# A change to a kernel

A Trainium2 kernel in raw Bass. Each change is traced through the code before it is run; then its result is given, and at the end why.

## The inputs

From the reference program:

~~~python
D_MODEL = 1024
BATCH = 1
SEQ = 512
DEPTH = 1
CONV_DIM = 1024
CONV_WIDTH = 3
DIFF_HEADS = 8
DIFF_HEAD_DIM = 64
DIFF_V_DIM = 2 * DIFF_HEAD_DIM
Q_BLOCK = 128
N_BUCKETS = 32
MAX_DISTANCE = 128
MEM_LEN = 256
CROSS_HEADS = 4
CROSS_HEAD_DIM = D_MODEL // CROSS_HEADS
PEER_HEADS = 8
N_KEYS = 128
N_EXPERTS = N_KEYS * N_KEYS
PEER_TOPK = 16
PEER_DK = 256
PEER_DK_HALF = PEER_DK // 2
PEER_CHUNK = 128
IN_SPLITS = [CONV_DIM, CONV_DIM, CONV_DIM,
             DIFF_HEADS * 2 * DIFF_HEAD_DIM,
             DIFF_HEADS * 2 * DIFF_HEAD_DIM,
             DIFF_HEADS * DIFF_V_DIM,
             D_MODEL, D_MODEL]
IN_COLS = sum(IN_SPLITS)
NSA_HEADS = 8
NSA_KV_HEADS = 2
NSA_HEAD_DIM = 64
NSA_REP = NSA_HEADS // NSA_KV_HEADS
CMP_BLOCK = 32
CMP_STRIDE = 16
SEL_BLOCK = 64
N_SELECT = 16
WINDOW = 512
NSA_WIDTH = NSA_HEADS * NSA_HEAD_DIM
KV_WIDTH = NSA_KV_HEADS * NSA_HEAD_DIM
GMLP_WIDTH = 256
GMLP_GROUPS = 4
GMLP_CHUNK = 128
CONV_WIDTH_2 = 256
CONV_TAPS = 31
def setup_inputs(seed=0):
    out = dict(first_inputs(seed))
    for name, value in second_inputs(seed + 1).items():
        if name != "x":
            out[name + "_2"] = value
    return out
def setup_inputs(seed=0):
    import zlib
    import numpy as np
    out = dict(_drawn_inputs(seed))
    spreads = {}
    factors = {'lambda_q1': 4.923,
     'lambda_k2': 8.0,
     'subln_g': 4.867,
     'norm_cross_g': 8.0,
     'norm_mem_g': 8.0,
     'norm_ffn_g': 8.0,
     'w_pq': 4.078,
     'sub_keys': 4.082,
     'peer_u': 4.498,
     'peer_v': 4.038,
     'mix_norm_g_2': 3.239,
     'gmlp_ln_g_2': 8.0,
     'gmlp_ln_b_2': 8.0,
     'gmlp_bs_2': 8.0,
     'conv_dw_b_2': 3.485,
     'conv_ln_g_2': 6.006,
     'conv_ln_b_2': 7.772,
     'mix_out_g_2': 3.643,
     'xattn_norm_g_2': 8.0,
     'mem_norm_g_2': 8.0,
     'ffn_norm_g_2': 4.855,
     'ffn_dw_b_2': 5.0,
     'final_norm_g_2': 2.897}
    for name, (base, spread) in spreads.items():
        noise = np.random.default_rng([zlib.crc32(name.encode()), seed]).standard_normal(out[name].shape)
        drawn = base * np.exp(spread * noise) if base else spread * noise
        out[name] = __import__('jax').numpy.asarray(drawn.astype(out[name].dtype))
    for name, factor in factors.items():
        out[name] = (out[name] * factor).astype(out[name].dtype)
    return out
~~~

## The kernel

This version passes the check below. Parts that the changes do not touch are left out, as marked.

~~~python
from contextlib import ExitStack
import numpy as np
import concourse.bass as bass
from concourse import mybir
F32 = mybir.dt.float32
U32 = mybir.dt.uint32
I32 = mybir.dt.int32
ALU = mybir.AluOpType
ACT = mybir.ActivationFunctionType
AX = mybir.AxisListType
NEG = -1e30
LAM_INIT = 0.8 - 0.6
COLS = [("mix", 8), ("cross", 8), ("mem", 8), ("convw", 24), ("subln", 1), ("ffn", 8), ("mix2", 8), ("x2", 8),
        ("mem2", 8), ("ffn2", 8), ("out2", 8), ("dww", 62), ("dwb", 2), ("fdw", 132), ("fdb", 44),
        ("pe", 64), ("bs", 4)]
COL_AT = {}
_n = 0
for _name, _w in COLS:
    COL_AT[_name] = _n
    _n += _w
NCOL = _n
ROWS = [("ln1g", 256), ("ln1b", 256), ("ln2g", 256), ("ln2b", 256), ("lq1", 64), ("lk1", 64), ("lq2", 64), ("lk2", 64)]
ROW_AT = {}
# ... lines 24 to 27 left out
NROW = _n
class Engine:
    def __init__(self, sem):
        self.sem, self.n, self.todo = sem, 0, []
    def __call__(self, waits, fn, inc=True):
        self.todo.append((tuple(waits), fn, self.sem if inc else None, 1))
        self.n += inc
        return (self.sem, self.n)
    def dma(self, waits, fn, sem, value):
        self.todo.append((tuple(waits), fn, sem, 16))
        return (sem, value)
    def run(self, eng):
        seen = []
        for waits, fn, sem, by in self.todo:
            for s, v in waits:
                if v and not any(s is a and v <= b for a, b in seen):
                    seen = [(a, b) for a, b in seen if a is not s] + [(s, v)]
                    eng.wait_ge(s, v)
            ins = fn(eng)
            if sem is not None:
                ins.then_inc(sem, by)
def program(nc, I, out):
    ctx = ExitStack()
    with ctx:
        def sb(name, shape, dt=F32):
            return ctx.enter_context(nc.sbuf_tensor(name, shape, dt))
        def semaphore(name):
            return ctx.enter_context(nc.semaphore(name))
        X = sb("X", [128, 4, 1024])
        RING = sb("RING", [128, 2, 4096])
        BIGF = sb("BIG", [128, 8 * 4096])
        BIG = BIGF[:, :].rearrange("p (a b) -> p a b", b=4096)
        WS = sb("WS", [128, 4, 128])
# ... lines 61 to 67 left out
        WK = sb("WK", [128, 8, 512])
# ... lines 69 to 71 left out
        banks = [ctx.enter_context(nc.psum_tensor(f"ps{i}", [128, 512], F32)) for i in range(8)]
        scratch = nc.dram_tensor("bias_scratch", [8, 640], F32, kind="Internal")
        T = Engine(semaphore("s_pe"))
        A = Engine(semaphore("s_act"))
        V = Engine(semaphore("s_dve"))
        G = Engine(semaphore("s_pool"))
        S = Engine(semaphore("s_sp"))
        def marks():
            return [(e.sem, e.n) for e in (T, A, V, G)]
        def load(eng, name, dst, src, waits=()):
            s = semaphore("d_" + name)
            return eng.dma(waits, lambda e: e.dma_start(dst, src), s, 16)
        def reg(i, *shape):
            v = BIG[:, i, :]
            if len(shape) == 1:
                return v[:, 0:shape[0]]
            n = int(np.prod(shape))
            names = "abc"[:len(shape)]
            return v[:, 0:n].rearrange("p (" + " ".join(names) + ") -> p " + " ".join(names),
                                       **dict(zip(names, shape)))
        def col(name, i=0, n=1):
            return cols[:, COL_AT[name] + i:COL_AT[name] + i + n]
        def row(name):
            at = ROW_AT[name]
            return rows[:, at:at + dict(ROWS)[name]]
        read = [[] for _ in range(8)]
        turn = [0]
        def bank():
            b = turn[0] % 8
            turn[0] += 1
            w, read[b] = read[b], None
            assert w is not None
            return b, banks[b], w
        ring_sem = [semaphore(f"d_ring{i}") for i in range(2)]
# ... lines 106 to 108 left out
        def weights(src, n):
            k = ring_n[0]
            ring_n[0] += 1
            i = k % 2
            ring_fill[i] += 16
            tok = S.dma(ring_used[i], lambda e: e.dma_start(RING[:, i, 0:n], src), ring_sem[i], ring_fill[i])
            return i, tok
        def chunk(name, c):
            src = I[name][c]
            n = src.shape[1]
            i, tok = weights(src, n)
            return i, tok, RING[:, i, 0:n].rearrange("p (k m) -> p k m", k=8)
# ... lines 121 to 144 left out
        def rstd(src, nt, width, eps, o, waits):
            ss = small[:, o:o + nt]
            toks = []
            for i in range(nt):
                toks.append(A(waits + toks[-1:], lambda e, i=i: e.activation(
                    WK[:, 0:2, :].rearrange("p a b -> p (a b)")[:, 0:width], src(i), ACT.Square,
                    accum_out=small[:, o + i:o + i + 1])))
            t = V(toks, lambda e: e.tensor_scalar(ss, ss, 1.0 / width, eps, ALU.mult, ALU.add))
            t = V([t], lambda e: e.reciprocal(ss, ss))
            return A([t], lambda e: e.activation(ss, ss, ACT.Sqrt))
        def transposed(src, nt, nk, gname, dst, waits, extra=None):
# ... lines 156 to 175 left out
            return last[-2:]
        def norm_T(src, nt, gname, dst, tmp, waits, eps=1e-6, o=0, pool=True):
            t = rstd(lambda i: src[:, i, :], nt, 1024, eps, o, waits)
            toks = []
            for i in range(nt):
                if i % 2 or pool:
                    toks.append((V if i % 2 else G)([t], lambda e, i=i: e.tensor_scalar(
                        tmp[:, i, :], src[:, i, :], small[:, o + i:o + i + 1], None, ALU.mult)))
                else:
                    toks.append(A([t], lambda e, i=i: e.activation(
                        tmp[:, i, :], src[:, i, :], ACT.Copy, scale=small[:, o + i:o + i + 1])))
            return transposed(lambda t_, k: tmp[:, t_, k * 128:(k + 1) * 128], nt, 8,
                              lambda k: col(gname, k), lambda k: dst[:, k, 0:nt * 128], toks)
        def proj_T(name, chunks, src, ntok, waits, evac):
            for c in chunks:
                i, tw, w = chunk(name, c)
                for m in range(w.shape[2] // 128):
                    b, ps, rd = bank()
                    for k in range(8):
                        tok = T(rd + waits + [tw], lambda e, k=k, m=m, ps=ps, w=w: e.matmul(
                            ps[:, 0:ntok], w[:, k, m * 128:(m + 1) * 128], src[:, k, 0:ntok],
                            start=k == 0, stop=k == 7), inc=k == 7)
                    read[b] = evac(c * 4 + m, ps, tok)
                    yield 6.8 * ntok / 512
                ring_used[i] = (tok,)
        def proj_tok(name, chunks, src, nt, waits, evac):
            for c in chunks:
                i, tw, w = chunk(name, c)
                n = w.shape[2]
                for t in range(nt):
                    b, ps, rd = bank()
                    for k in range(8):
                        tok = T(rd + waits + [tw], lambda e, k=k, t=t, ps=ps, w=w: e.matmul(
                            ps[:, 0:n], src[:, k, t * 128:(t + 1) * 128], w[:, k, :],
                            start=k == 0, stop=k == 7), inc=k == 7)
                    read[b] = evac(c, t, ps, tok)
                    yield 6.8
                ring_used[i] = (tok,)
        def to(dst, scale=1.0, waits=(), toks=None):
            def evac(m, ps, tok):
                d = dst(m)
                n = d.shape[-1]
                if m % 2:
                    r = V([tok, *waits], lambda e: e.tensor_scalar(d, ps[:, 0:n], scale, None, ALU.mult))
                else:
                    r = A([tok, *waits], lambda e: e.activation(d, ps[:, 0:n], ACT.Copy, scale=scale))
                toks[m % 2] = r
                return [r]
            return evac
        def residual(toks):
            def evac(c, t, ps, tok):
                d = X[:, t, c * 512:(c + 1) * 512]
                r = V([tok], lambda e: e.tensor_tensor(d, ps[:, :], d, ALU.add))
                toks[0] = r
                return [r]
            return evac
        HT = reg(6, 8, 512)
        def run(gen):
            for _ in gen:
                pass
        def softmax_rows(ps, n, bias, L, o, waits, scale_max=None):
            t1 = V(waits, lambda e: e.tensor_tensor_reduce(
                out=L[:, 0:n], in0=ps, in1=bias, scale=1.0, scalar=-3e38, op0=ALU.add, op1=ALU.max,
                accum_out=small[:, o:o + 1]))
            t2 = V([t1], lambda e: e.tensor_scalar(small[:, o + 1:o + 2], small[:, o:o + 1], -1.0, None, ALU.mult))
            t3 = A([t2], lambda e: e.activation(L[:, 0:n], L[:, 0:n], ACT.Exp, bias=small[:, o + 1:o + 2],
                                                accum_out=small[:, o + 2:o + 3]))
            return t3, t1
        t_h = norm_T(X, 4, "mix", HT, reg(5, 4, 1024), [t_x])
        RA, RB, RC, RD, RE = (reg(i, 8, 512) for i in range(5))
# ... lines 246 to 253 left out
        s_sc = semaphore("d_scratch")
# ... lines 255 to 280 left out
        def on_cx(m, ps, tok):
            m -= 16
            t = V([tok] + tcc, lambda e: e.tensor_tensor(RA[:, m, :], ps[:, :], RA[:, m, :], ALU.mult))
            c = V([t, t_cols], lambda e: e.tensor_scalar(RB[:, m, :], RA[:, m, :], col("convw", 16 + m), None, ALU.mult))
            for j in (1, 2):
                c = V([c], lambda e, j=j: e.scalar_tensor_tensor(
                    out=RB[:, m, j:512], in0=RA[:, m, 0:512 - j], scalar=col("convw", 8 * (2 - j) + m),
                    in1=RB[:, m, j:512], op0=ALU.mult, op1=ALU.add))
            t_conv[m] = c
            return [t]
        run(proj_T("w_in", [4, 5], HT, 512, t_h, on_cx))
        t_y = [None]
        def on_cb(m, ps, tok):
            t_y[0] = V([tok, t_conv[m]], lambda e: e.tensor_tensor(RA[:, m, :], ps[:, :], RB[:, m, :], ALU.mult))
            return [t_y[0]]
# ... lines 296 to 300 left out
        def on_gc(m, ps, tok):
            m -= 48
            t = A([tok] + t_mg[0:1] * (m > 0), lambda e: e.activation(WK[:, 6 + m % 2, :], ps[:, :], ACT.Sigmoid))
            t_mg[0] = V([t] + tyc, lambda e: e.tensor_tensor(RB[:, m, :], RB[:, m, :], WK[:, 6 + m % 2, :], ALU.mult))
            return [t]
# ... lines 306 to 313 left out
        def on_v(c, t, ps, tok):
            return to(lambda m: Vt[:, t, (c - 10) * 512:(c - 9) * 512], toks=tv)(t, ps, tok)
        run(proj_tok("w_in", [10, 11], HT, 4, t_h, on_v))
        O = reg(5, 4, 1024)
# ... lines 318 to 321 left out
        def da_logits(u):
            h, qb = units[u]
            nk = (qb + 1) * 128
            r = []
            for c in range(2):
                b, ps, rd = bank()
                tok = T(rd + tq + tk, lambda e, c=c, ps=ps: e.matmul(
                    ps[:, 0:nk], RA[64 * c:64 * c + 64, h, qb * 128:(qb + 1) * 128],
                    RC[64 * c:64 * c + 64, h, 0:nk], start=True, stop=True))
                r.append((b, ps, tok))
            st[u] = r
        def da_soft(u):
# ... lines 334 to 338 left out
            for c in range(2):
                b, ps, tok = st[u][c]
                L = WK[:, 2 * par + c, :]
# ... lines 342 to 354 left out
        def da_trans(u):
            h, qb = units[u]
            par = u % 2
            b, ps, rd = bank()
            for k in range(qb + 1):
                tok = T(rd + [st[u]["p"]], lambda e, k=k: e.transpose(
                    ps[:, k * 128:(k + 1) * 128], WK[:, 2 * par, k * 128:(k + 1) * 128], ident[:, :]), inc=k == qb)
            w = [tok] + ([st[u - 2]["pv"]] if u >= 2 else [])
            r = A(w, lambda e: e.activation(WK[:, 4 + par, 0:(qb + 1) * 128], ps[:, 0:(qb + 1) * 128], ACT.Copy))
            read[b] = [r]
            st[u]["a"] = [tok, r]
            st[u]["t"] = r
        t_o = [None]
        def da_pv(u):
            h, qb = units[u]
            par = u % 2
            b, ps, rd = bank()
            for k in range(qb + 1):
                tok = T(rd + [st[u]["t"]] + tv, lambda e, k=k: e.matmul(
                    ps[:, 0:128], WK[:, 4 + par, k * 128:(k + 1) * 128], Vt[:, k, h * 128:(h + 1) * 128],
                    start=k == 0, stop=k == qb), inc=k == qb)
            st[u]["pv"] = tok
            t1 = V([tok] + free_hank, lambda e: e.tensor_copy(O[:, qb, h * 128:(h + 1) * 128], ps[:, 0:128]))
            t_o[0] = t1
            read[b] = [t1]
        n = len(units)
        for i in range(n + 3):
            if 1 <= i < n + 1:
# ... lines 383 to 391 left out
        for qb in range(4):
            for j in range(2):
                d = WK[:, 0, :]
                t = A([t_o[0]] + marks()[0:1] + sq[-1:], lambda e, qb=qb, j=j: e.activation(
                    WK[:, j, :], O[:, qb, j * 512:(j + 1) * 512], ACT.Square))
                t = V([t], lambda e, qb=qb, j=j: e.tensor_reduce(
                    out=ms[:, qb * 8 + 4 * j:qb * 8 + 4 * j + 4],
                    in_=WK[:, j, :].rearrange("p (h d) -> p h d", h=4), axis=AX.X, op=ALU.add))
                sq.append(t)
        t = V([sq[-1]], lambda e: e.tensor_scalar(ms, ms, 1.0 / 128, 1e-5, ALU.mult, ALU.add))
        t = V([t], lambda e: e.reciprocal(ms, ms))
# ... lines 403 to 410 left out
        def on_ga(m, ps, tok):
            m -= 56
            tga[0] = A([tok], lambda e: e.activation(RC[:, m, :], ps[:, :], ACT.Sigmoid))
            return [tga[0]]
        run(proj_T("w_in", [14, 15], HT, 512, t_h, on_ga))
        def on_ya(m, ps, tok):
            t = V([tok, tga[0]], lambda e: e.tensor_tensor(RC[:, m, :], ps[:, :], RC[:, m, :], ALU.mult))
            t_mg[0] = V([t, t_merge1], lambda e: e.tensor_tensor(RB[:, m, :], RB[:, m, :], RC[:, m, :], ALU.add))
            return [t]
        run(proj_T("w_attn_out", [0, 1], RA, 512, t_oT, on_ya))
        tx = [None]
        run(proj_tok("w_mix_out", [0, 1], RB, 4, [t_mg[0]], residual(tx)))
        NS = 5
        SLOT0 = 6400
        W0 = SLOT0 + 2048 * NS
        def at(o, *shape):
            n = int(np.prod(shape))
            v = BIGF[:, o:o + n]
            if len(shape) == 1:
                return v
            names = "abcd"[:len(shape)]
            return v.rearrange("p (" + " ".join(names) + ") -> p " + " ".join(names), **dict(zip(names, shape)))
        def half(h):
            return X[:, 2 * h:2 * h + 2, :]
        def residual_half(h, toks):
            def evac(c, t, ps, tok):
                d = X[:, 2 * h + t, c * 512:(c + 1) * 512]
                r = V([tok], lambda e: e.tensor_tensor(d, ps[:, :], d, ALU.add))
                toks[0] = r
                return [r]
            return evac
        def memory_kv(tag, memory, gm, wk_, wv_, base, M, MT, TMP, waits):
            KT, VT = at(base, 8, 256), at(base + 2048, 2, 1024)
            start = marks() + waits
            tm = load(A, "mem" + tag, M, memory.rearrange("a (t p) d -> p (a t) d", p=128), start)
            t_m = norm_T(M, 2, gm, MT, TMP, start + [tm], o=8, pool=False)
            kk, vv = [None, None], [None, None]
            yield from proj_T(wk_[0], wk_[1], MT, 256, t_m,
                              lambda m, ps, tok: to(lambda m_: KT[:, m_, :], toks=kk)(m - 4 * wk_[1][0], ps, tok))
            def on_vv(c, t, ps, tok):
                o = (c - wv_[1][0]) * 512
                return to(lambda m: VT[:, t, o:o + 512], toks=vv)(t, ps, tok)
            yield from proj_tok(wv_[0], wv_[1], MT, 2, t_m, on_vv)
            return KT, VT, kk, vv
        def cross(h2, gx, kv, wq, wo, HTh, QT, TMP, tx):
            KT, VT, kk, vv = kv
            t_h = norm_T(half(h2), 2, gx, HTh, TMP, marks() + tx, pool=False)
            qq = [None, None]
            start = marks()
            yield from proj_T(wq, [0, 1], HTh, 256, t_h, to(lambda m: QT[:, m, :], 1.0 / 16, start, qq))
            OT = HTh
            wk1 = marks()
            st = {}
            pend = {}
            def logits(u):
                h, qb = u // 2, u % 2
                b, ps, rd = bank()
                for j in range(2):
                    tok = T(rd + qq + kk, lambda e, j=j: e.matmul(
                        ps[:, 0:256], QT[:, 2 * h + j, qb * 128:(qb + 1) * 128], KT[:, 2 * h + j, :],
                        start=j == 0, stop=j == 1), inc=j == 1)
                st[u] = (b, ps, tok)
            def soft(u):
                b, ps, tok = st[u]
                L = WK[:, u % 3, 0:256]
                o = 80 + 4 * (u % 3)
                w = [st[u - 3]] if u >= 3 else wk1
                t1 = V([tok] + w, lambda e: e.tensor_reduce(out=small[:, o:o + 1], in_=ps[:, 0:256], axis=AX.X,
                                                            op=ALU.max, negate=True))
                t2 = A([t1] + w, lambda e: e.activation(L, ps[:, 0:256], ACT.Exp, bias=small[:, o:o + 1],
                                                        accum_out=small[:, o + 1:o + 2]))
                read[b] = [t2]
                t3 = V([t2], lambda e: e.reciprocal(small[:, o + 2:o + 3], small[:, o + 1:o + 2]))
                st[u] = V([t3], lambda e: e.tensor_scalar(L, L, small[:, o + 2:o + 3], None, ALU.mult))
            def trans(u):
                h, qb = u // 2, u % 2
                b, ps, rd = bank()
                for k in range(2):
                    tok = T(rd + [st[u]], lambda e, k=k: e.transpose(
                        ps[:, k * 128:(k + 1) * 128], WK[:, u % 3, k * 128:(k + 1) * 128], ident[:, :]), inc=k == 1)
                st[u] = tok
                buf = WK[:, 3 + 2 * (h % 2):5 + 2 * (h % 2), qb * 128:(qb + 1) * 128]
                w = [tok] + ([pend[h - 2]] if h >= 2 else wk1)
                r = A(w, lambda e: e.activation(buf, ps[:, 0:256].rearrange("p (a b) -> p a b", a=2), ACT.Copy))
# ... lines 495 to 498 left out
            def pv(h):
                for d in range(2):
                    b, ps, rd = bank()
                    for k in range(2):
                        tok = T(rd + vv + [pend[h]], lambda e, k=k, d=d, ps=ps: e.matmul(
                            ps[:, 0:256], VT[:, k, h * 256 + d * 128:h * 256 + (d + 1) * 128],
                            WK[:, 3 + 2 * (h % 2) + k, 0:256], start=k == 0, stop=k == 1), inc=k == 1)
                    read[b] = to(lambda m: OT[:, m, :], waits=[q_done], toks=oo)(2 * h + d, ps, tok)
                pend[h] = tok
            q_done = (T.sem, T.n)
            for i in range(11):
# ... lines 510 to 513 left out
                if 2 <= i < 10:
                    trans(i - 2)
                if i >= 4 and i % 2 == 0:
                    pv((i - 4) // 2)
                yield 4.0
            tx2 = [None]
            yield from proj_tok(wo, [0, 1], OT, 2, oo, residual_half(h2, tx2))
            return tx2
        lent_at = [4096]
        def part(n, dt=F32):
            lent_at[0] += n
            v = BIGF[:, lent_at[0] - n:lent_at[0]]
            return v if dt is F32 else v.bitcast(dt)
        IDX = part(512, I32).rearrange("p (t n) -> p t n", t=4)
        GS = part(512).rearrange("p (t n) -> p t n", t=4)
        v16 = part(256).rearrange("p (t n) -> p t n", t=16)
        i16 = part(256, U32).rearrange("p (t n) -> p t n", t=16)
        f16_ = part(256).rearrange("p (t n) -> p t n", t=16)
        ts = part(128).rearrange("p (t n) -> p t n", t=8)
        tc = part(128, U32).rearrange("p (t n) -> p t n", t=8)
        cu = part(128, U32)
        ids = part(64 * 2)
        assert lent_at[0] <= SLOT0
        cand = WK[:, 0:4, :].rearrange("p a b -> p (a b)").rearrange("p (h n) -> p h n", h=8)
        eq = WK[:, 4:8, :].rearrange("p a b -> p (a b)")
        cf = small[:, 352:480]
        dots = small[:, 480:488]
        acts = small[:, 488:496]
        def top16(src, vals, idx, n, waits):
            for hf in range(2):
                sl = slice(8 * hf, 8 * hf + 8)
                w = [V(waits, lambda e, i=i, sl=sl: e.max(out=vals(i)[:, sl], in_=src(i))) for i in range(n)]
                x = [V([w[i]], lambda e, i=i, sl=sl: e.max_index(out=idx(i)[:, sl], in_max=vals(i)[:, sl],
                                                                in_values=src(i))) for i in range(n)]
                if hf == 0:
                    m = [V([x[i]], lambda e, i=i, sl=sl: e.match_replace(
                        out=src(i), in_to_replace=vals(i)[:, sl], in_values=src(i), imm_value=-3.0e38))
                        for i in range(n)]
                    waits = [m[-1]]
                yield 0
            return x[-1]
        def choose(t_, SCt, waits):
            a = yield from top16(lambda i: SCt[:, i, :], lambda i: v16[:, i, :], lambda i: i16[:, i, :], 16, waits)
            v4 = v16.rearrange("p (h c) k -> p h c k", c=2)
            f4 = f16_.rearrange("p (h c) k -> p h c k", c=2)
            b_ = V([a], lambda e: e.tensor_copy(f16_, i16))
            c = V([a], lambda e: e.tensor_tensor(
                cand.rearrange("p h (i j) -> p h i j", i=16),
                v4[:, :, 0, :].unsqueeze(3).to_broadcast([128, 8, 16, 16]),
                v4[:, :, 1, :].unsqueeze(2).to_broadcast([128, 8, 16, 16]), ALU.add))
            yield 0
            c_ = yield from top16(lambda i: cand[:, i, :], lambda i: ts[:, i, :], lambda i: tc[:, i, :], 8, [c])
            tcf = tc.rearrange("p h k -> p (h k)")
            e3 = eq.rearrange("p (k i) -> p k i", i=16)
            idx_t = IDX[:, t_, :]
            d = c_
            for s in range(2):
                if s == 0:
                    d = V([d], lambda e: e.tensor_scalar(cu, tcf, 4, None, ALU.logical_shift_right))
                else:
                    d = V([d], lambda e: e.tensor_scalar(cu, tcf, 15, None, ALU.bitwise_and))
                d = V([d], lambda e: e.tensor_copy(cf, cu))
                d = V([d, t_iota], lambda e, e3=e3: e.tensor_tensor(
                    e3, iota16[:, :].unsqueeze(1).to_broadcast([128, 128, 16]),
                    cf.unsqueeze(2).to_broadcast([128, 128, 16]), ALU.is_equal))
                d = V([d, b_], lambda e, s=s: e.tensor_tensor(
                    eq.rearrange("p (h k i) -> p h k i", h=8, k=16), eq.rearrange("p (h k i) -> p h k i", h=8, k=16),
                    f4[:, :, s, :].unsqueeze(2).to_broadcast([128, 8, 16, 16]), ALU.mult))
                out_ = ids if s == 0 else cf
                d = V([d], lambda e, out_=out_, e3=e3: e.tensor_reduce(out=out_, in_=e3, axis=AX.X, op=ALU.add))
                yield 0
            ti = V([d], lambda e: e.scalar_tensor_tensor(out=idx_t, in0=ids, scalar=128.0, in1=cf,
                                                        op0=ALU.mult, op1=ALU.add))
            g3 = GS[:, t_, :].rearrange("p (h k) -> p h k", h=8)
            f = V([c_], lambda e: e.tensor_tensor(g3, ts, ts[:, :, 0:1].to_broadcast([128, 8, 16]), ALU.subtract))
            f = A([f], lambda e: e.activation(GS[:, t_, :], GS[:, t_, :], ACT.Exp))
            f = V([f], lambda e: e.tensor_reduce(out=small[:, 160:168], in_=g3, axis=AX.X, op=ALU.add))
            f = V([f], lambda e: e.reciprocal(small[:, 160:168], small[:, 160:168]))
            f = V([f], lambda e: e.tensor_tensor(g3, g3, small[:, 160:168].unsqueeze(2).to_broadcast([128, 8, 16]),
                                                ALU.mult))
            chosen[t_] = (ti, f)
            yield 0
        chosen = {}
        HFs = [at(0, 2, 1024), at(2048, 2, 1024)]
        t_hfs = [None, None]
        def experts(h2, HTh, QH, SC, tx):
            HF = HFs[h2]
            base = marks()
            t_h = norm_T(half(h2), 2, "ffn", HTh, HF, base + tx, pool=False)
            GB = WK[:, 6:8, :].rearrange("p a b -> p (a b)")
            t_fg = load(A, f"fg{h2}", GB, bass.AP(I["norm_ffn_g"].tensor, 0, [[0, 128], [1, 1024]]), base)
            pe_done = [(T.sem, T.n)]
            for i in range(2):
                t_hfs[h2] = V([t_fg] + pe_done, lambda e, i=i: e.tensor_tensor(HF[:, i, :], HF[:, i, :], GB, ALU.mult))
            ring_k, t_keys = weights(I["sub_keys"], 2048)
            KEYS = RING[:, ring_k, 0:2048].rearrange("p (a b) -> p a b", a=16)
            KEYS2 = WK[:, 2:6, :].rearrange("p a b -> p (a b)").rearrange("p (a b) -> p a b", a=16)
            t_keys = A([t_keys] + base, lambda e: e.activation(KEYS2, KEYS, ACT.Copy))
            ring_used[ring_k] = (t_keys,)
            sct = [None, None]
            qh_used = [base, base]
            for c in range(4):
                tt = [None, None]
                yield from proj_T("w_pq", [c], HTh, 256, t_h,
                                  lambda m, ps, tok, c=c, tt=tt: to(lambda m_: QH[:, c % 2, m_ % 4, :],
                                                                    waits=qh_used[c % 2], toks=tt)(m, ps, tok))
                for t_ in range(2):
                    b, ps, rd = bank()
                    for j in range(4):
                        tok = T(rd + tt + [t_keys], lambda e, j=j, t_=t_, c=c, ps=ps: e.matmul(
                            ps[:, j * 128:(j + 1) * 128], QH[:, c % 2, j, t_ * 128:(t_ + 1) * 128],
                            KEYS2[:, 4 * c + j, :], start=True, stop=True), inc=j == 3)
                    read[b] = to(lambda m, c=c: SC[:, m, 4 * c:4 * c + 4, :].rearrange("p a b -> p (a b)"),
                                 waits=base, toks=sct)(t_, ps, tok)
                    yield 0.9
                qh_used[c % 2] = [tok]
            return sct + [(T.sem, T.n)]
        slot = [BIGF[:, SLOT0 + 2048 * i:SLOT0 + 2048 * (i + 1)] for i in range(NS)]
        slot_sem = [semaphore(f"d_slot{i}") for i in range(NS)]
        slot_used = [[] for _ in range(NS)]
        count = [0]
        def gather(t_, c, ti):
            k = count[0]
            count[0] += 1
            i = k % NS
            return i, G.dma([ti] + list(slot_used[i]), lambda e: e.indirect_dma_start(
                out=slot[i], out_offset=None, in_=I["uv"],
                in_offset=bass.IndirectOffsetOnAxis(ap=IDX[:, t_, c:c + 1], axis=0)),
                slot_sem[i], 16 * (k // NS + 1))
        xw = {}
        group = [0]
        def accumulate(g):
            t_, i, tw, par = g
            xw[t_] = V([tw, xw[t_]], lambda e: e.scalar_tensor_tensor(
                out=X[:, t_, :], in0=slot[i][:, 1024:2048], scalar=acts[:, par:par + 1], in1=X[:, t_, :],
                op0=ALU.mult, op1=ALU.add))
            slot_used[i] = [xw[t_]]
        def peer(h2, tx):
            HF = HFs[h2]
            pending = []
            for t_ in (2 * h2, 2 * h2 + 1):
                xw[t_] = tx[0]
                for c in range(128):
                    while t_ not in chosen:
                        yield "wait"
                    ti, tg = chosen[t_]
                    par = group[0] % 8
                    group[0] += 1
                    i, td = gather(t_, c, ti)
                    u = slot[i][:, 0:1024]
                    td = V([td, t_hfs[h2]], lambda e, u=u, par=par, t_=t_: e.tensor_tensor_reduce(
                        out=u, in0=HF[:, t_ % 2, :], in1=u, scale=1.0, scalar=0.0,
                        op0=ALU.mult, op1=ALU.add, accum_out=dots[:, par:par + 1]))
                    ta = A([td], lambda e, par=par: e.activation(acts[:, par:par + 1], dots[:, par:par + 1], ACT.Gelu))
                    ta = A([ta, tg], lambda e, par=par, c=c, t_=t_: e.activation(
                        acts[:, par:par + 1], acts[:, par:par + 1], ACT.Copy, scale=GS[:, t_, c:c + 1]))
                    if pending:
                        accumulate(pending.pop())
                    pending.append((t_, i, ta, par))
                    yield 1
            accumulate(pending.pop())
        def weave(work, pg, each):
            tm = tp = 0.0
            live_m = live_p = True
            while live_m or live_p:
                if live_p and (tp <= tm or not live_m):
                    r = next(pg, None)
                    if r is None:
                        live_p = False
                    elif r == "wait":
                        tp = tm + 1e-6
                    else:
                        tp += each
                else:
                    r = next(work, None)
                    if r is None:
                        live_m = False
                    else:
                        tm += r
        start3 = marks()
        KV1, HT1, QT1 = W0 + 4096, at(W0 + 8192, 8, 256), at(W0 + 10240, 8, 256)
        SC0 = at(SLOT0 + 3 * 2048, 2, 16, 128)
        SC1 = at(W0 + 4096, 2, 16, 128)
        QH = at(W0 + 12288, 2, 4, 256)
        res = {}
        def first_a():
            res["kv1"] = yield from memory_kv("1", I["mem"], "mem", ("w_ckv", [0, 1]), ("w_ckv", [2, 3]), KV1,
                                              at(SLOT0, 2, 1024), at(SLOT0 + 2048, 8, 256),
                                              at(SLOT0 + 4096, 2, 1024), start3)
            res["x0"] = yield from cross(0, "cross", res["kv1"], "w_cq", "w_co", HT1, QT1, QT1.rearrange(
                "p a b -> p (a b)").rearrange("p (a b) -> p a b", a=2), tx)
            w = yield from experts(0, HT1, QH, SC0, res["x0"])
            base = marks()
            yield from choose(0, SC0[:, 0, :, :], w + base)
            for i in range(3):
                slot_used[i] = base
            res["w"] = w
        run(first_a())
        def second_kv():
            return memory_kv("2", I["mem_2"], "mem2", ("xk2", [0, 1]), ("xv2", [0, 1]), W0,
                             at(W0 + 8192, 2, 1024), at(W0 + 10240, 8, 256), at(W0 + 12288, 2, 1024), [])
        def first_b():
            yield from choose(1, SC0[:, 1, :, :], res["w"])
            x1 = yield from cross(1, "cross", res["kv1"], "w_cq", "w_co", HT1, QT1, QT1.rearrange(
                "p a b -> p (a b)").rearrange("p (a b) -> p a b", a=2), tx)
            res["x1"] = x1
            w = yield from experts(1, HT1, QH, SC1, x1)
            w = w + marks()
            for i in (2, 3):
                yield from choose(i, SC1[:, i - 2, :, :], w)
                yield 20.0
            res["kv2"] = yield from second_kv()
        def peer_a():
            g = peer(0, res["x0"])
            yield next(g)
            yield from g
        first = first_b()
        for _ in range(100):
            if 1 in chosen:
                break
            next(first)
        slot_used[3] = slot_used[4] = [chosen[1][0], chosen[1][1]] + marks()
        weave(first, peer_a(), 2.95)
        K0 = W0 + 4096
        KN = at(K0, 4, 512)
        ZH = at(K0 + 2048, 2, 512)
        VN = at(K0 + 3072, 4, 280)
        H1 = at(K0 + 4192, 2, 32)
        KC = at(K0 + 4256, 32)
        VC = at(K0 + 4288, 128)
        W2 = at(K0 + 4416, 2, 64)
        CARRY = at(K0 + 4544, 44, 2)
        L0 = K0 + 5120
        HTb = at(0, 8, 256)
        QN = at(L0, 4, 256)
        ZG = at(L0 + 1024, 2, 512)
        CV = at(L0 + 2048, 2, 256)
        ZT = at(L0 + 2560, 2, 256)
        Y = at(L0 + 3072, 2, 1024)
        YT = at(0, 8, 256)
        AF = at(L0, 22, 256)
        FG1 = at(L0 + 5632, 1024)
        s2 = {"peb": None}
        def row_norm(h, gname, dst, o, waits, tag, FG):
            t_f1 = load(A, "row" + tag, FG, bass.AP(I[gname].tensor, 0, [[0, 128], [1, 1024]]), waits)
            t = rstd(lambda i: X[:, 2 * h + i, :], 2, 1024, 1e-6, o, waits)
            ys = []
            for i in range(2):
                ys.append(V([t, t_f1], lambda e, i=i: e.scalar_tensor_tensor(
                    out=dst[:, i, :], in0=X[:, 2 * h + i, :], scalar=small[:, o + i:o + i + 1], in1=FG,
                    op0=ALU.mult, op1=ALU.mult)))
            return ys
        def layer_norm(src, dst, gname, bname, o, waits):
            t = V(waits, lambda e: e.bn_stats(out=small[:, o:o + 6], in_=src))
            t = V([t], lambda e: e.bn_aggr(out=small[:, o + 6:o + 8], in_=small[:, o:o + 6]))
            t = V([t], lambda e: e.tensor_scalar(small[:, o + 7:o + 8], small[:, o + 7:o + 8], 1e-6, None, ALU.add))
            t = V([t], lambda e: e.reciprocal(small[:, o + 7:o + 8], small[:, o + 7:o + 8]))
            t = A([t], lambda e: e.activation(small[:, o + 7:o + 8], small[:, o + 7:o + 8], ACT.Sqrt))
            t = V([t], lambda e: e.tensor_scalar(dst, src, small[:, o + 6:o + 7], small[:, o + 7:o + 8],
                                                ALU.subtract, ALU.mult))
            t = V([t, t_rows], lambda e: e.tensor_tensor(dst, dst, row(gname), ALU.mult))
            return V([t], lambda e: e.tensor_tensor(dst, dst, row(bname), ALU.add))
        def second(h, tx):
            o0 = 256 * h
            tk = slice(o0, o0 + 256)
            woven = h == 0
            base = marks() + tx
            ys = row_norm(h, "final_g1", half(h), 16, base, f"a{h}", FG1)
            base = marks()
            t_h = norm_T(half(h), 2, "mix2", HTb, Y, base + ys, pool=not woven)
            yield 3.0
            tqn, tkn, tvn = [None, None], [None, None], [None, None]
            yield from proj_T("w_in2a", [0], HTb, 256, t_h, to(lambda m: QN[:, m, :], 0.125, toks=tqn))
            yield from proj_T("w_in2b", [0], HTb, 256, t_h, to(lambda m: KN[:, m, tk], toks=tkn))
            yield from proj_tok("w_in2c", [0], HTb, 2, t_h,
                                lambda c, t, ps, tok: to(lambda m: VN[:, 2 * h + m, :], toks=tvn)(t, ps, tok))
            tzg = [None]
            def on_zg(c, t, ps, tok):
                tzg[0] = A([tok], lambda e: e.activation(ZG[:, t, :], ps[:, :], ACT.Gelu_apprx_tanh))
                return [tzg[0]]
            yield from proj_tok("w_in2d", [0], HTb, 2, t_h, on_zg)
            tzc = [None] * 4
            def on_zc(m, ps, tok):
                if m < 2:
                    r = A([tok], lambda e: e.activation(ZH[:, m, tk], ps[:, 0:256], ACT.Copy))
                    tzc[m] = r
                    return [r]
                r = A([tok], lambda e: e.activation(ZT[:, m - 2, :], ps[:, 0:256], ACT.Sigmoid))
                tzc[m - 2] = V([r, tzc[m - 2]], lambda e: e.tensor_tensor(
                    ZH[:, m - 2, tk], ZH[:, m - 2, tk], ZT[:, m - 2, :], ALU.mult))
                return [r]
            yield from proj_T("w_in2e", [0], HTb, 256, t_h, on_zc)
            GT = small[:, 192:240].rearrange("p (t n) -> p t n", t=2)
# ... lines 807 to 853 left out
            if h == 1:
                s_vc = semaphore("d_vc")
# ... lines 856 to 876 left out
            if h == 0:
                wide = WK[:, :, :].rearrange("p a b -> p (a b)")
                EP = wide[:, 0:1536].rearrange("p (a b) -> p a b", a=6)
                PT = wide[:, 1536:3072].rearrange("p (a b) -> p a b", a=6)
            else:
                EP, PT = at(SLOT0, 6, 512), at(SLOT0 + 3072, 6, 512)
            def nsa_logits(u):
                qb, r, g = units[u]
                nk = (qb + 1) * 128
                pr = slice(64 * g, 64 * g + 64)
                q = QN[pr, r, (qb % 2) * 128:(qb % 2 + 1) * 128]
                st[u]["l"] = []
                for K, nn in ((KN[pr, 2, 0:nk], nk), (KN[pr, 3, 0:nk], nk), (KC[pr, 0:ncmp], ncmp)):
                    b, ps, rd = bank()
                    tok = T(rd + tqn + tkn + tkc, lambda e, K=K, nn=nn, ps=ps: e.matmul(
                        ps[:, 0:nn], q, K, start=True, stop=True))
                    st[u]["l"].append((b, ps, tok))
            def nsa_soft(u):
# ... lines 895 to 908 left out
                L = EP[:, 3 * par + 2, :]
# ... lines 910 to 1044 left out
            def on_up(m, ps, tok):
# ... lines 1046 to 1069 left out
                return [y]
            yield from proj_T("w_up", list(range(11)), HTb, 256, t_h, on_up)
            pst = [bank() for _ in range(4)]
            for c in range(6):
# ... lines 1074 to 1076 left out
                for t_ in range(2):
                    for hh in range(2):
# ... lines 1079 to 1086 left out
                        if c == 5:
                            d = X[:, 2 * h + t_, hh * 512:(hh + 1) * 512]
                            tx = [V([tok], lambda e, ps=ps, d=d: e.tensor_tensor(d, ps[:, :], d, ALU.add))]
                            read[b] = tx
                        yield 0.85 * nk
                ring_used[i] = (tok,)
            OUT = at(L0, 2, 1024)
            ys = row_norm(h, "final_g", OUT, 0, marks() + tx, f"b{h}", FG1)
            for i in range(2):
                tok_out[0] = S.dma([ys[i]], lambda e, i=i: e.dma_start(
                    out[0, (2 * h + i) * 128:(2 * h + i + 1) * 128, :], OUT[:, i, :]), s_out, 16 * (2 * h + i + 1))
            s2["out"] = tok_out[0]
        VCs = [VC, at(SLOT0 + 6144, 128)]
        s_out = semaphore("d_out")
        tok_out = [None]
        def peer_b():
            yield from peer(1, res["x1"])
        weave(second(0, [xw[1]]), peer_b(), 3.5)
        run(second(1, [xw[3], s2["out"]]))
        block = ctx.enter_context(nc.Block())
        @block.sync
        def _(eng):
            S.run(eng)
            eng.wait_ge(s_out, 64)
            eng.wait_ge(s_sc, 16)
        @block.tensor
        def _(eng):
            T.run(eng)
        @block.scalar
        def _(eng):
            A.run(eng)
        @block.vector
        def _(eng):
            V.run(eng)
        @block.gpsimd
        def _(eng):
            G.run(eng)
def one_hot_buckets():
    dist = np.arange(512)
    nf = np.maximum(dist, 1).astype(np.float32)
    large = 16 + (np.log(nf / np.float32(16)) / np.float32(np.log(8.0)) * np.float32(16)).astype(np.int32)
    bucket = np.where(dist < 16, dist, np.minimum(large, 31))
    oh = np.zeros((32, 640), np.float32)
    oh[bucket[511 - np.arange(512)], np.arange(512)] = 1.0
    return oh
def kernel(**inputs):
    import concourse.bacc as bacc
    from concourse.bass_utils import run_bass_kernel_spmd
    a = {k: np.asarray(v) for k, v in inputs.items()}
    def chunks(w, width=512):
        k, n = w.shape
        return np.ascontiguousarray(
            w.reshape(k // 128, 128, n // width, width).transpose(2, 1, 0, 3)).reshape(n // width, 128, -1)
    def c(v, n):
        return np.ascontiguousarray(v.reshape(n, 128).T)
# ... lines 1142 to 1144 left out
    for name, src in (("w_in", "w_in"), ("w_conv_out", "w_conv_out"), ("w_attn_out", "w_attn_out"),
                      ("w_mix_out", "w_mix_out"), ("w_cq", "w_cq"), ("w_ckv", "w_ckv"), ("w_co", "w_co"),
                      ("w_pq", "w_pq"), ("w_out2", "w_out_2"), ("xq2", "xattn_wq_2"), ("xk2", "xattn_wk_2"),
                      ("xv2", "xattn_wv_2"), ("xo2", "xattn_wo_2")):
# ... lines 1149 to 1164 left out
    w1 = a["cmp_w1_2"][0].reshape(2, 32, 64, 64).transpose(2, 0, 1, 3).reshape(64, 4096)
# ... lines 1166 to 1184 left out
    arrays, I = {}, {}
    for name, v in send.items():
        v = np.ascontiguousarray(v)
        arrays[f"in_{name}"] = v
        I[name] = nc.dram_tensor(f"in_{name}", v.shape, mybir.dt.from_np(v.dtype), kind="ExternalInput").ap()
    out = nc.dram_tensor("out_0", (1, 512, 1024), F32, kind="ExternalOutput").ap()
# ... lines 1191 to 1194 left out
~~~

## The check

Each version is built for the chip and then run in the instruction-level simulator with its race detector on. The run must end, and the outputs must be finite and agree with the reference within bounds. A version can fail by a data race, a semaphore race, a deadlock, NaN or inf, wrong values, a read of memory that it has not written, or a refusal by the build. The simulator fills memory that was never written with NaN and refuses most reads of bytes that still belong to an earlier tile.

## Change 1, to the kernel above

~~~diff
--- before.py
+++ after.py
@@ -421,6 +421,8 @@
         tx = [None]
         run(proj_tok("w_mix_out", [0, 1], RB, 4, [t_mg[0]], residual(tx)))
         NS = 5
+        EACH = 2.35
+        DBGT = []
         SLOT0 = 6400
         W0 = SLOT0 + 2048 * NS
         def at(o, *shape):
@@ -534,25 +536,30 @@
         cu = part(128, U32)
         ids = part(64 * 2)
         assert lent_at[0] <= SLOT0
-        cand = WK[:, 0:4, :].rearrange("p a b -> p (a b)").rearrange("p (h n) -> p h n", h=8)
-        eq = WK[:, 4:8, :].rearrange("p a b -> p (a b)")
+        scratch_wk = (WK[:, 0:4, :].rearrange("p a b -> p (a b)"), WK[:, 4:8, :].rearrange("p a b -> p (a b)"))
+        scratch_w0 = (at(W0, 2048), at(W0 + 2048, 2048))
         cf = small[:, 352:480]
         dots = small[:, 480:488]
         acts = small[:, 488:496]
         def top16(src, vals, idx, n, waits):
             for hf in range(2):
                 sl = slice(8 * hf, 8 * hf + 8)
-                w = [V(waits, lambda e, i=i, sl=sl: e.max(out=vals(i)[:, sl], in_=src(i))) for i in range(n)]
-                x = [V([w[i]], lambda e, i=i, sl=sl: e.max_index(out=idx(i)[:, sl], in_max=vals(i)[:, sl],
-                                                                in_values=src(i))) for i in range(n)]
+                x = []
+                for i in range(n):
+                    w = V(waits if i == 0 or hf else (), lambda e, i=i, sl=sl: e.max(out=vals(i)[:, sl], in_=src(i)))
+                    x.append(V([w], lambda e, i=i, sl=sl: e.max_index(out=idx(i)[:, sl], in_max=vals(i)[:, sl],
+                                                                      in_values=src(i))))
+                    if hf == 0:
+                        m = V([x[-1]], lambda e, i=i, sl=sl: e.match_replace(
+                            out=src(i), in_to_replace=vals(i)[:, sl], in_values=src(i), imm_value=-3.0e38))
+                    if i % 2:
+                        yield 4.0
                 if hf == 0:
-                    m = [V([x[i]], lambda e, i=i, sl=sl: e.match_replace(
-                        out=src(i), in_to_replace=vals(i)[:, sl], in_values=src(i), imm_value=-3.0e38))
-                        for i in range(n)]
-                    waits = [m[-1]]
-                yield 0
+                    waits = [m]
             return x[-1]
-        def choose(t_, SCt, waits):
+        def choose(t_, SCt, waits, room):
+            cand = room[0].rearrange("p (h n) -> p h n", h=8)
+            eq = room[1]
             a = yield from top16(lambda i: SCt[:, i, :], lambda i: v16[:, i, :], lambda i: i16[:, i, :], 16, waits)
             v4 = v16.rearrange("p (h c) k -> p h c k", c=2)
             f4 = f16_.rearrange("p (h c) k -> p h c k", c=2)
@@ -561,7 +568,7 @@
                 cand.rearrange("p h (i j) -> p h i j", i=16),
                 v4[:, :, 0, :].unsqueeze(3).to_broadcast([128, 8, 16, 16]),
                 v4[:, :, 1, :].unsqueeze(2).to_broadcast([128, 8, 16, 16]), ALU.add))
-            yield 0
+            yield 8.0
             c_ = yield from top16(lambda i: cand[:, i, :], lambda i: ts[:, i, :], lambda i: tc[:, i, :], 8, [c])
             tcf = tc.rearrange("p h k -> p (h k)")
             e3 = eq.rearrange("p (k i) -> p k i", i=16)
@@ -581,7 +588,7 @@
                     f4[:, :, s, :].unsqueeze(2).to_broadcast([128, 8, 16, 16]), ALU.mult))
                 out_ = ids if s == 0 else cf
                 d = V([d], lambda e, out_=out_, e3=e3: e.tensor_reduce(out=out_, in_=e3, axis=AX.X, op=ALU.add))
-                yield 0
+                yield 20.0
             ti = V([d], lambda e: e.scalar_tensor_tensor(out=idx_t, in0=ids, scalar=128.0, in1=cf,
                                                         op0=ALU.mult, op1=ALU.add))
             g3 = GS[:, t_, :].rearrange("p (h k) -> p h k", h=8)
@@ -592,7 +599,7 @@
             f = V([f], lambda e: e.tensor_tensor(g3, g3, small[:, 160:168].unsqueeze(2).to_broadcast([128, 8, 16]),
                                                 ALU.mult))
             chosen[t_] = (ti, f)
-            yield 0
+            yield 4.0
         chosen = {}
         HFs = [at(0, 2, 1024), at(2048, 2, 1024)]
         t_hfs = [None, None]
@@ -648,7 +655,7 @@
                 out=X[:, t_, :], in0=slot[i][:, 1024:2048], scalar=acts[:, par:par + 1], in1=X[:, t_, :],
                 op0=ALU.mult, op1=ALU.add))
             slot_used[i] = [xw[t_]]
-        def peer(h2, tx):
+        def peer(h2, tx, each):
             HF = HFs[h2]
             pending = []
             for t_ in (2 * h2, 2 * h2 + 1):
@@ -670,29 +677,25 @@
                     if pending:
                         accumulate(pending.pop())
                     pending.append((t_, i, ta, par))
-                    yield 1
+                    yield each
             accumulate(pending.pop())
-        def weave(work, pg, each):
-            tm = tp = 0.0
-            live_m = live_p = True
-            while live_m or live_p:
-                if live_p and (tp <= tm or not live_m):
-                    r = next(pg, None)
-                    if r is None:
-                        live_p = False
-                    elif r == "wait":
-                        tp = tm + 1e-6
-                    else:
-                        tp += each
+        def weave(*gens):
+            clock = [0.0] * len(gens)
+            live = list(range(len(gens)))
+            while live:
+                i = min(live, key=lambda j: clock[j])
+                r = next(gens[i], None)
+                if r is None:
+                    live.remove(i)
+                    DBGT.append((i, clock[i]))
+                elif r == "wait":
+                    clock[i] = min(clock[j] for j in live if j != i) + 1e-6
                 else:
-                    r = next(work, None)
-                    if r is None:
-                        live_m = False
-                    else:
-                        tm += r
+                    clock[i] += r
+            DBGT.append("-")
         start3 = marks()
         KV1, HT1, QT1 = W0 + 4096, at(W0 + 8192, 8, 256), at(W0 + 10240, 8, 256)
-        SC0 = at(SLOT0 + 3 * 2048, 2, 16, 128)
+        SC0 = at(W0, 2, 16, 128)
         SC1 = at(W0 + 4096, 2, 16, 128)
         QH = at(W0 + 12288, 2, 4, 256)
         res = {}
@@ -704,8 +707,8 @@
                 "p a b -> p (a b)").rearrange("p (a b) -> p a b", a=2), tx)
             w = yield from experts(0, HT1, QH, SC0, res["x0"])
             base = marks()
-            yield from choose(0, SC0[:, 0, :, :], w + base)
-            for i in range(3):
+            yield from choose(0, SC0[:, 0, :, :], w + base, scratch_wk)
+            for i in range(NS):
                 slot_used[i] = base
             res["w"] = w
         run(first_a())
@@ -713,27 +716,23 @@
             return memory_kv("2", I["mem_2"], "mem2", ("xk2", [0, 1]), ("xv2", [0, 1]), W0,
                              at(W0 + 8192, 2, 1024), at(W0 + 10240, 8, 256), at(W0 + 12288, 2, 1024), [])
         def first_b():
-            yield from choose(1, SC0[:, 1, :, :], res["w"])
             x1 = yield from cross(1, "cross", res["kv1"], "w_cq", "w_co", HT1, QT1, QT1.rearrange(
                 "p a b -> p (a b)").rearrange("p (a b) -> p a b", a=2), tx)
             res["x1"] = x1
+            while 1 not in chosen:
+                yield "wait"
             w = yield from experts(1, HT1, QH, SC1, x1)
-            w = w + marks()
+            res["w1"] = w + marks()
+            while 3 not in chosen:
+                yield "wait"
+            res["kv2"] = yield from second_kv()
+        def choices():
+            yield from choose(1, SC0[:, 1, :, :], res["w"], scratch_w0)
+            while "w1" not in res:
+                yield "wait"
             for i in (2, 3):
-                yield from choose(i, SC1[:, i - 2, :, :], w)
-                yield 20.0
-            res["kv2"] = yield from second_kv()
-        def peer_a():
-            g = peer(0, res["x0"])
-            yield next(g)
-            yield from g
-        first = first_b()
-        for _ in range(100):
-            if 1 in chosen:
-                break
-            next(first)
-        slot_used[3] = slot_used[4] = [chosen[1][0], chosen[1][1]] + marks()
-        weave(first, peer_a(), 2.95)
+                yield from choose(i, SC1[:, i - 2, :, :], res["w1"], scratch_w0)
+        weave(first_b(), peer(0, res["x0"], 2.95), choices())
         K0 = W0 + 4096
         KN = at(K0, 4, 512)
         ZH = at(K0 + 2048, 2, 512)
@@ -1099,10 +1098,9 @@
         VCs = [VC, at(SLOT0 + 6144, 128)]
         s_out = semaphore("d_out")
         tok_out = [None]
-        def peer_b():
-            yield from peer(1, res["x1"])
-        weave(second(0, [xw[1]]), peer_b(), 3.5)
+        weave(second(0, [xw[1]]), peer(1, res["x1"], EACH))
         run(second(1, [xw[3], s2["out"]]))
+        print(DBGT)
         block = ctx.enter_context(nc.Block())
         @block.sync
         def _(eng):
~~~

### Trace

1. The diff in order. `EACH` and `DBGT` are Python values. `scratch_wk` and `scratch_w0` replace the fixed `cand`/`eq`; the second pair is BIG columns W0..W0+4096. `top16` fuses max, max_index and match_replace per row and drops the waits on rows after the first in pass 0. `choose` takes `room`, and its yields carry costs. `peer` takes `each`. `weave` takes any number of generators. `SC0` moves from slots 3 and 4 to W0. `slot_used` gets `base` for all five slots. `first_b` loses its choose calls and gains two polling loops. `choices()` is new. `peer_a`, `peer_b` and the preliminary stepping loop go. A `print` is added.

2. Addresses first. SLOT0 = 6400 and NS = 5, so W0 = 6400 + 10240 = 16640. SC0 is 2·16·128 = 4096 columns, 16640..20736. KV1 is W0+4096..W0+8192, HT1 runs to W0+10240, QT1 to W0+12288, QH to W0+14336 = 30976, under 32768. SC1 lies on KV1. `scratch_w0` is W0..W0+2048 for `cand` and W0+2048..W0+4096 for `eq`. Both halves therefore lie exactly on SC0: `cand` on SC0[:,0] and `eq` on SC0[:,1].

3. Does writing SC0 at W0 in experts(0) hit live data? memory_kv("1") uses KV1 and slots 0..2; cross(0) uses HT1, QT1, KV1 and WK. Nothing printed in section 3 uses W0..W0+4096 earlier. Older data from the first phase is ordered by `waits=base` in the SC evacuation, with `base = marks()` covering T, A, V and G.

4. Does choose(1) destroy its own source? Its source is SC0[:,1], columns W0+2048..4096, under `eq`. The first pass reads and replaces these rows. `a` is the last max_index of pass 1. `c = V([a], ...)` then writes `cand` at W0..W0+2048. The second top16 starts on `[c]` and returns `c_`. Only then does `d = V([d, t_iota], ...)` write `e3`, which is `eq`. After `a`, SC0[:,1] is never read: `c` reads v16 and the copy reads i16. The overlap is dead data.

5. Is `cand` over SC0[:,0] safe? choose(0) reads that tile, using WK as its own room. It is run to its end by `run(first_a())`. All its accesses are earlier Vector instructions, the later ones waiting on V tokens. By choose(1)'s `[a]` wait they have completed. The tile was first written by an evacuation that res["w"] (= `sct` plus T) covers.

6. The fused top16. Row 0, pass 0: max waits `waits`; max_index waits `[w]`; match_replace waits `[x[-1]]` and so also follows max. Row 1: max waits nothing. It reads src(1), which the producers wrote before the token that V already waited on at row 0; a wait on the queue holds everything behind it. Match_replace(0) writes src(0) alone, so row 1 needs nothing from it. Row 15 (or row 7 for `cand`) behaves alike.
   Pass 1: `waits = [m]`, the last match_replace. The engine's queue is strict FIFO by the Trainium skill's page on the TensorE queues and depths, so that count covers rows 0..14 as well. The max in pass 1 writes `vals(i)[:, 8:16]`, disjoint from the first half. The return is the last max_index, with every earlier count below it.

7. Could reused scratch clash between choose calls? v16, i16, f16_, ts, tc, cu, ids, cf and small 160:168 are shared. `choices()` runs 1, 2, 3 one after another and choose(0) ended before. The reads of v16, i16 and f16_ precede later V waits in the same call. `ti` reads ids and cf; the following `f` on V has a higher count, A waits it, and V waits A, so `ti` is complete before the next call.

8. cross(1) uses WK, HT1, QT1, KV1, X, small 0..1 and 80..91; peer uses the slots, HF, X[:, t_, :], small 480..495, and reads rows t_ of IDX and GS in the lent part. choose(1) uses W0..W0+4096, the lent part 4096..6400, and small 160:168 and 352:480. choose(1)'s are disjoint from the others', except that for t_=1 peer reads the IDX and GS rows that choose(1) writes, which the tokens in `chosen[1]` order. `choices` takes no bank and no ring half, so the bank rotation and its assert keep their order. cross(1) begins with `marks()`, issued after choose(0), so the WK use as `scratch_wk` is ordered before the A writes of rstd. Operand legality: `scratch_w0` is F32 SBUF on V with the same 3-D and 4-D views as before.

9. choose(0) in WK: it waits `w + base`, with base taken after experts(0). T reads of KEYS2 and V reads of GB lie under that mark. It closes.

10. Gathers. Slots 3 and 4 used to wait for choose(1), since SC0 sat there. With SC0 gone, the last earlier use of these columns (12544..16640) is in the first phase. The memory TMP ends at SLOT0+6144, exactly where slot 3 begins. `slot_used[i] = base` covers all compute up to the end of experts(0). Counting: k=0..4 wait for base, k=5 waits slot 0's `accumulate` token, with value 16·(5//5+1)=32. The last of peer(0), k=255, gives slot 0, value 832. One gather per slot is in flight, because reuse waits for the accumulate, which waits on the previous one through V and A.

11. SC1 over KV1 in choices: experts(1) starts after cross(1), and its evacuations wait `base`, including the T reads of KT and VT. choose(2) waits `res["w1"]`, set only after the experts return. `cand`/`eq` there cover W0..W0+4096, used before only by choose(1) on V.

12. second_kv writes KT/VT at W0 over `cand`/`eq`. Is it issued too early? `while 3 not in chosen: yield "wait"` precedes it, and `chosen[3]` is set after the last V instruction is queued. `start = marks()` is evaluated on the generator's first step, so it holds that V count. rstd on A waits `start`; the matmuls wait t_m; the evacuations wait `tok`. Every writer of KT and VT follows the choose(3) reads.

13. The new weave: can `min` meet an empty sequence, or can waiters stall? Costs: choose(1) is 64 + 8 + 32 + 40 + 4 = 148. cross(1) is about 27 + 44 + 27 = 98, so first_b polls from 98 to about 148 while choices and peer advance. experts(1) adds about 61, to about 209; choices polls from 148 until then. Choose 2 and 3 end near 505. peer reaches t_=1 at 128·2.95 = 378, after chosen[1]. Each waiter has its producer live: choices is live when chosen[3] is set, because `yield 4.0` follows. In the second call peer(1) finds 2 and 3 chosen and never waits.

14. Deadlock on the engines? Each token in a wait list is created before its user is queued, so any interleaving gives an acyclic order. `slot_used` and `xw` are read after they are set; peer's pending depth of one keeps slot k-5 accumulated before reuse.

15. The second weave with EACH = 2.35 moves peer(1) earlier, apart from its first step, which now follows the first step of second(0). HTb is 0..2048 and HFs[1] is 2048..4096, so they are disjoint. second(0) begins with marks(), covering the V reads of HFs[0], SC1 and the choose scratch. K0 onward is ordered the same way. Parts of `second`, `transposed` and `cross` are left out; their resources in the printed lines do not meet the new scratch.

16. Weighing. No fault was found. The riskiest new access is `eq` of choose(1) over SC0[:,1], its own source; `c = V([a], ...)` and `d = c_` close it. The next is second_kv over W0, closed by the polling on chosen[3] and `marks()`. The forecast is that the version passes.

Verdict before the run: it passes the check (chance of passing: 88 in 100).

### Result

The version passed the check.

## Why change 1 passed

A near version failed with a data race:

~~~text
RaceCondition: Single-core race (core 0)
WRITE(WK) without proper synchronization with prior op READ(WK) which is PE instruction #1573, but this WRITE is only synchronized with PE instructions through #1572.
Prior Instruction I-2180 :  PE Matmult wait:S[s_dve]>=788 out=[dt.float32@ps7_set:[[512, 128], [1, 128]]] in=[dt.float32@ident_set:[[128, 128], [1, 128]], dt.float32@WK_set+512:[[4096, 128], [1, 128]]] start_tensor_calc=True stop_tensor_calc=True is_transpose=True tile_size=(128, 128) tile_position=(0, 0) 
[cut]
~~~

From that version to this one:

~~~diff
--- before.py
+++ after.py
@@ -422,5 +422,5 @@
         run(proj_tok("w_mix_out", [0, 1], RB, 4, [t_mg[0]], residual(tx)))
         NS = 5
-        EACH = 3.4
+        EACH = 2.35
         DBGT = []
         SLOT0 = 6400
@@ -537,6 +537,6 @@
         ids = part(64 * 2)
         assert lent_at[0] <= SLOT0
-        cand = WK[:, 0:4, :].rearrange("p a b -> p (a b)").rearrange("p (h n) -> p h n", h=8)
-        eq = WK[:, 4:8, :].rearrange("p a b -> p (a b)")
+        scratch_wk = (WK[:, 0:4, :].rearrange("p a b -> p (a b)"), WK[:, 4:8, :].rearrange("p a b -> p (a b)"))
+        scratch_w0 = (at(W0, 2048), at(W0 + 2048, 2048))
         cf = small[:, 352:480]
         dots = small[:, 480:488]
@@ -558,5 +558,7 @@
                     waits = [m]
             return x[-1]
-        def choose(t_, SCt, waits):
+        def choose(t_, SCt, waits, room):
+            cand = room[0].rearrange("p (h n) -> p h n", h=8)
+            eq = room[1]
             a = yield from top16(lambda i: SCt[:, i, :], lambda i: v16[:, i, :], lambda i: i16[:, i, :], 16, waits)
             v4 = v16.rearrange("p (h c) k -> p h c k", c=2)
@@ -706,5 +708,5 @@
             w = yield from experts(0, HT1, QH, SC0, res["x0"])
             base = marks()
-            yield from choose(0, SC0[:, 0, :, :], w + base)
+            yield from choose(0, SC0[:, 0, :, :], w + base, scratch_wk)
             for i in range(NS):
                 slot_used[i] = base
@@ -726,9 +728,9 @@
             res["kv2"] = yield from second_kv()
         def choices():
-            yield from choose(1, SC0[:, 1, :, :], res["w"])
+            yield from choose(1, SC0[:, 1, :, :], res["w"], scratch_w0)
             while "w1" not in res:
                 yield "wait"
             for i in (2, 3):
-                yield from choose(i, SC1[:, i - 2, :, :], res["w1"])
+                yield from choose(i, SC1[:, i - 2, :, :], res["w1"], scratch_w0)
         weave(first_b(), peer(0, res["x0"], 2.95), choices())
         K0 = W0 + 4096
~~~

The weave now runs `choose(1)` beside `cross(1)`. Cross keeps its softmax rows in WK: `L = WK[:, u % 3, 0:256]`, read by the transposes of `WK[:, u % 3, ...]`. `choose(1)` orders itself only by `res["w"]`, a list made in `first_a`, by `t_iota`, and by its own V and A tokens, so it has no wait for a PE read made by `cross(1)`.

It stays right because `yield from choose(1, SC0[:, 1, :, :], res["w"], scratch_w0)` puts `cand` and `eq` at W0..W0+4096, which `cross(1)`, `experts(1)` and `peer` do not touch. The overlap with SC0 is with scores already used: `c = V([a], ...)` follows the last read of the source.

The near version had `cand` in `WK[:, 0:4, :]` for every call. Its message shows a PE transpose reading `WK_set+512`, which is row 1, the row of cross units with `u % 3` equal to 1. A WK write was synchronised with PE only through #1572, not #1573. The writer is not named; likely it is a Vector write to `cand` by `choose(1)`, such as `c` or a match_replace. The message shows the rule: a write needs proper synchronization, such as a wait, that covers the prior read on another engine.

On a chip. No chip run of this version is shown, and a pass in the simulator leaves that open.

The trace in hindsight. The forecast was right. Step 8 decided it, by setting the WK use of `cross(1)` against W0..W0+4096 for `choose(1)`; steps 4 and 5 closed the overlap with SC0. Step 11 has one slip that does not change the result: W0..W0+4096 was used before not only by `choose(1)` on V, since it also held SC0, which the evacuations of `experts(0)` wrote from A and V and `choose(0)` read and rewrote; step 5 and `res["w"]` order those uses. Recounted: 148 for `choose(1)`, about 98 for cross, about 61 for experts, 378 for half of `peer`, gather value 832 at k=255, and TMP ending at SLOT0+6144.

The pass settles the doubts over the rows without waits in `top16`, slots 3 and 4 released on `base`, and the polling on `chosen[3]`, as far as the simulator checks them. Steps 8 and 15 rest partly on left-out lines of `cross` and `second`.

To carry over. When a generator that ran alone is woven beside another, check each scratch buffer it writes against the buffers of everything now beside it, since a wait list made before the weave orders none of the neighbour's later reads.
